# A change to a kernel

A Trainium2 kernel in raw Bass. Each change is traced through the code before it is run; then its result is given, and at the end why.

## The inputs

From the reference program:

~~~python
D_MODEL = 1024
BATCH = 1
SEQ = 512
DEPTH = 2
CHUNK = 64
N_MIXERS = 2
EPS = 1e-6
RET_HEADS = 4
RET_QK_DIM = D_MODEL // RET_HEADS
RET_V_DIM = 2 * D_MODEL // RET_HEADS
RET_QK_WIDTH = RET_HEADS * RET_QK_DIM
RET_WIDTH = RET_HEADS * RET_V_DIM
ROPE_BASE = 10000.0
ATT_HEADS = 16
ATT_HEAD_DIM = 2 * D_MODEL // ATT_HEADS
ATT_WIDTH = ATT_HEADS * ATT_HEAD_DIM
LEFT_CHUNKS = 8
BAND = (LEFT_CHUNKS + 1) * CHUNK
MAX_REL = 2 * CHUNK
N_RET_LAYERS = (DEPTH + 1) // 2
N_ATT_LAYERS = DEPTH // 2
DEPTH_2 = 1
D_MIX = 1024
GDN_HEADS = 4
GDN_HEAD_DIM = 128
GDN_WIDTH = 512
GDN_CONV = 4
GDN_CHUNK = 64
DSA_HEADS = 4
DSA_HEAD_DIM = 64
DSA_WIDTH = 256
DSA_Q_RANK = 256
DSA_KV_RANK = 128
IDX_HEADS = 4
IDX_DIM = 64
DSA_TOPK_MAX = 256
Q_BLOCK = 128
CONV_CH = 256
CONV_WIDTH = 31
MEM_LEN = 256
XA_HEADS = 4
XA_HEAD_DIM = 128
XA_WIDTH = 512
D_FF = 4 * D_MODEL
N_IN = 3 * GDN_WIDTH + GDN_WIDTH + 2 * GDN_HEADS + DSA_Q_RANK + DSA_KV_RANK + IDX_DIM + IDX_HEADS + 2 * CONV_CH
def setup_inputs(seed=0):
    out = dict(first_inputs(seed))
    for name, value in second_inputs(seed + 1).items():
        if name != "x":
            out[name + "_2"] = value
    return out
def setup_inputs(seed=0):
    import zlib
    import numpy as np
    out = dict(_drawn_inputs(seed))
    spreads = {}
    factors = {'att_q_g': 6.611,
     'att_k_g': 7.118,
     'norm_mix_2': 3.734,
     'gdn_norm_2': 8.0,
     'dsa_q_norm_2': 8.0,
     'dsa_k_norm_2': 8.0,
     'conv_dw_b_2': 6.028,
     'conv_ln_g_2': 28.724,
     'conv_ln_b_2': 22.474,
     'norm_mem_2': 8.0,
     'norm_cross_2': 8.0,
     'xa_q_norm_2': 8.0,
     'xa_k_norm_2': 8.0,
     'norm_mlp_2': 12.751}
    for name, (base, spread) in spreads.items():
        noise = np.random.default_rng([zlib.crc32(name.encode()), seed]).standard_normal(out[name].shape)
        drawn = base * np.exp(spread * noise) if base else spread * noise
        out[name] = __import__('jax').numpy.asarray(drawn.astype(out[name].dtype))
    for name, factor in factors.items():
        out[name] = (out[name] * factor).astype(out[name].dtype)
    return out
~~~

## The kernel

This version passes the check below. Parts that the changes do not touch are left out, as marked.

~~~python
from contextlib import ExitStack
import numpy as np
import concourse.bass as bass
from concourse import mybir
ALU = mybir.AluOpType
ACT = mybir.ActivationFunctionType
AX = mybir.AxisListType
F32 = mybir.dt.float32
F32R = mybir.dt.float32r
I32 = mybir.dt.int32
P = 128
D = 1024
S = 512
KT = D // P
NT = S // P
# ... lines 16 to 20 left out
GH, GD = 4, 128
# ... lines 22 to 24 left out
MEM = 256
# ... lines 26 to 28 left out
RING = 4
# ... lines 30 to 68 left out
    def done(self, name=None):
        self.count += 1
        if name is not None:
            self.marks[name] = (self.count, self.loop)
        return self.sem, 1
# ... lines 74 to 80 left out
    def at(self, name, i=None):
        value, loop = self.known.get(name, (1, None))
        if loop is None:
            return self.sem, value
        per, start, first = self.known["loop " + loop]
        return self.sem, (i - first) * per + value
# ... lines 87 to 95 left out
def build(nc, ins, out, known):
    ctx = ExitStack()
    with ctx:
        def sb(name, shape, dt=F32, where=ctx):
            return where.enter_context(nc.sbuf_tensor(name, shape, dt))
        def sem(name):
            return ctx.enter_context(nc.semaphore(name))
# ... lines 103 to 114 left out
        xT = sb("xT", [P, KT, S])
# ... lines 116 to 120 left out
        goz = nc.alloc_sbuf_tensor_at("gdn_o_gated", [P, NT, GH, P], F32, offset=nc.sbuf_base - 2 * KT * S * 4)
# ... lines 122 to 124 left out
        wh = sb("wh", [P, RING, KT, P], F32R)
        wl = sb("wl", [P, RING, KT, P], F32R)
        ident = const[:, 0:P]
# ... lines 128 to 133 left out
        acc = [ctx.enter_context(nc.psum_tensor(f"acc{b}", [P, S], F32)) for b in range(2)]
        sc = [ctx.enter_context(nc.psum_tensor(f"sc{b}", [P, S], F32)) for b in range(2)]
        ob = [ctx.enter_context(nc.psum_tensor(f"ob{b}", [P, S], F32)) for b in range(2)]
        st = ctx.enter_context(nc.psum_tensor("st", [P, S], F32))
        bc = ctx.enter_context(nc.psum_tensor("bc", [P, S], F32))
        raw_full = [sem(f"raw_full{s}") for s in range(RING)]
        high_done = sem("high_done")
        split_done = sem("split_done")
        unit_used = sem("unit_used")
# ... lines 143 to 145 left out
        decay_in, bias_in, mem_in = sem("decay_in"), [sem("bias_in0"), sem("bias_in1")], sem("mem_in")
# ... lines 147 to 151 left out
        PE = Steps(sem("tensor_steps"), known.get("PE", {}))
        AC = Steps(sem("scalar_steps"), known.get("AC", {}))
        V = Steps(sem("vector_steps"), known.get("V", {}))
# ... lines 155 to 159 left out
        def at(name, shape, offset, dt=F32):
            size = 4
            for n in shape[1:]:
                size *= n
            assert offset + size <= REGION, (name, offset + size)
            return nc.alloc_sbuf_tensor_at(name, shape, dt, offset=region + offset)
# ... lines 166 to 170 left out
        ADA_PART = [(1, 0), (1, 4), (0, 0), (0, 4)]
# ... lines 172 to 199 left out
        Mh = at("Mh", [P, KT, S], 0, F32R)
        Ml = at("Ml", [P, KT, S], 16 * KB, F32R)
# ... lines 202 to 245 left out
        m_tok = at("mem_tok", [P, 2, D], 32 * KB)
        mT = at("mem_t", [P, KT, MEM], 40 * KB)
# ... lines 248 to 269 left out
        MIX_COLUMN = {"gate": 2764, "u": 2508, "cq": 2056, "ckv": 2312, "q": 0, "k": 512, "v": 1024, "z": 1536}
# ... lines 271 to 287 left out
        U = {}
# ... lines 289 to 293 left out
        def rows(w, k0, k1, c0, n=P):
            return w[k0 * P:k1 * P, bass.ds(c0, n)].rearrange("(k p) n -> p k n", p=P)
        def product(e, bank, u, c, rhs_high, rhs_low, start=True, stop=True, k1=KT, inputs=None, late=None, hook=None):
            s = c % RING
            e.wait_ge(split_done, u + 1)
            for k in range(k1):
                if inputs is not None:
                    e.wait_ge(*V.at(f"{inputs}h{k}"))
                if late is not None and late[0] == k:
                    e.wait_ge(*late[1])
                e.matmul(bank[:, :], wh[:, s, k, :], rhs_high(k), start=(start and k == 0), stop=False)
                e.matmul(bank[:, :], wh[:, s, k, :], rhs_low(k), start=False, stop=False)
                last = e.matmul(bank[:, :], wl[:, s, k, :], rhs_high(k), start=False,
                                stop=(stop and k == k1 - 1))
                if k == k1 - 1:
                    last.then_inc(unit_used, 1)
                if hook is not None:
                    hook(k)
        def feat(e, bank, u, c, inputs=None):
            product(e, bank, u, c, lambda k: hh[:, k, :], lambda k: hl[:, k, :], inputs=inputs)
        def pair(e, u, c, inputs=None, free=None, high=None, low=None, hooks={}):
# ... lines 315 to 318 left out
            for n, (b, k) in enumerate(order):
                s = (c + b) % RING
                if n in hooks:
                    hooks[n]()
                if k == 0:
                    e.wait_ge(split_done, u + b + 1)
# ... lines 325 to 328 left out
                e.matmul(acc[b][:, :], wh[:, s, k, :], high[:, k, :], start=(k == 0), stop=False)
                e.matmul(acc[b][:, :], wh[:, s, k, :], low[:, k, :], start=False, stop=False)
                last = e.matmul(acc[b][:, :], wl[:, s, k, :], high[:, k, :], start=False, stop=(k == KT - 1))
                if k == KT - 1:
                    last.then_inc(unit_used, 1)
        def tok(e, u, c, tag, free, lh=hh, ll=hl, tiles=NT, between=None, banks=acc):
            s = c % RING
            assert s % 2 == 0
            e.wait_ge(split_done, u + 2)
            for t in range(tiles):
# ... lines 339 to 341 left out
                for k in range(KT):
                    h, l = lh[:, k, t * P:(t + 1) * P], ll[:, k, t * P:(t + 1) * P]
                    e.matmul(o, h, wh[:, s:s + 2, k, :], start=(k == 0), stop=False)
                    e.matmul(o, h, wl[:, s:s + 2, k, :], start=False, stop=False)
                    last = e.matmul(o, l, wh[:, s:s + 2, k, :], start=False, stop=(k == KT - 1))
                if t == tiles - 1:
                    last.then_inc(unit_used, 2)
# ... lines 349 to 352 left out
        def columns(e, x, c0, start, stop, name=None, n=NT, parts=P, of=None):
            for t in range(n):
                last = e.matmul(st[:, c0 + t:c0 + t + 1], x[:, t * P:(t + 1) * P],
# ... lines 356 to 360 left out
        def turned_squares(e, x, bank, name):
            for t in range(NT):
                last = e.transpose(bank[:, t * P:(t + 1) * P], x[:, t * P:(t + 1) * P], ident)
            last.then_inc(*PE.done(name))
        def step(e, ins, steps, name=None):
            ins.then_inc(*steps.done(name))
            e.wait_ge(*steps.last())
        def rsqrt(e, n, scale, name=None, c0=0):
            step(e, e.tensor_scalar(rs[:, 1, 0:n], st[:, c0:c0 + n], scale, EPS, ALU.mult, ALU.add), V)
# ... lines 370 to 380 left out
        def spread(e, name, n=NT, c0=0, bank=None):
            for t in range(n):
                last = e.transpose((bc if bank is None else bank)[:, t * P:(t + 1) * P],
                                   rs[:, 0, c0 + t:c0 + t + 1].to_broadcast([P, P]), ident)
            last.then_inc(*PE.done(name))
        def squares(e, tag, ready, xin=None, n=S):
            for k in range(KT):
# ... lines 388 to 390 left out
                e.activation(sq[:, k % 2, 0:n], (xT if xin is None else xin)[:, k, :], ACT.Square)\
# ... lines 392 to 400 left out
        def norm_spread(e, tag, nt=NT):
            e.wait_ge(*V.at(f"{tag}root"))
            spread(e, f"{tag}bc", nt)
# ... lines 404 to 406 left out
        def norm_vector(e, tag, g, bias=None, xin=None, normed=None, hhi=None, hlo=None, n=S):
            xin, normed, hhi, hlo = (xT, hn, hh, hl) if xin is None else (xin, normed, hhi, hlo)
# ... lines 409 to 433 left out
        def out_squares(e, tag, turns, tiles, before=None):
            with e.Fori(0, turns) as i:
# ... lines 436 to 438 left out
                for b in range(tiles):
                    e.wait_ge(*V.at(f"{tag}x{b}", i))
                    e.activation(sq[:, b % 2, :].unsqueeze(1), xT[:, bass.ds(i * tiles + b, 1), :], ACT.Square)\
                     .then_inc(*AC.done(f"{tag}sq{b}"))
                AC.leave(turns)
        def add_squares(e, tag, b, i):
            e.wait_ge(*AC.at(f"{tag}sq{b}", i))
            e.wait_ge(*V.last())
            e.tensor_tensor(dg[:, :], dg[:, :], sq[:, b % 2, :], ALU.add).then_inc(*V.done(f"{tag}ss{b}"))
        def flat_high(e, tag, name, j, g):
            e.wait_ge(*V.at(f"{name}x{j}"))
# ... lines 450 to 456 stand in the diff
                                   op0=ALU.mult, op1=ALU.subtract).then_inc(*V.done(f"{tag}h{j}"))
        def out_tensor(e, tag, free, ready, gaps=None, between=None):
            c = U[tag]
            def turn(i):
                for half in range(2):
                    for b in range(2):
                        if half == 0:
# ... lines 464 to 466 left out
                        product(e, ob[b], c + i * 4 + 2 * half + b, c + 2 * half + b,
# ... lines 468 to 479 left out
        def out_vector(e, tag, gate, between=None, sums=True):
# ... lines 481 to 483 left out
            with e.Fori(0, KT // 2) as i:
                V.enter(tag, i)
                for b in range(2):
                    x = xT[:, bass.ds(i * 2 + b, 1), :]
                    p = acc[b][:, :].unsqueeze(1)
                    e.wait_ge(unit_used, c + i * 4 + b + 3)
# ... lines 490 to 513 left out
        def _(e):
            def load(u, c, turn, src, k1=KT, n=P, col=0, k0=0):
                s = c % RING
                if c >= RING or not isinstance(turn, int):
                    e.wait_ge(split_done, u - RING + 1)
                e.dma_start(raw[:, s, k0:k1, col:col + n], src).then_inc(raw_full[s], 16)
            for t in range(NT):
                e.dma_start(x_tok[:, t, :], ins["x"][0, t * P:(t + 1) * P, :]).then_inc(x_in[t], 16)
            def load_ada0(n):
                part, k0 = ADA_PART[n]
                for j in range(KT // 2):
                    e.dma_start(ada_w0[n][:, 2 * j:2 * j + 2, :],
                                rows(ins["ada_w"][0], 2 * j, 2 * j + 2, part * D + k0 * P, S)).then_inc(ada_in[n][j], 16)
            load_ada0(0)
            load_ada0(1)
            w = ins["ret_w_in"][0]
# ... lines 530 to 543 left out
            for k in range(KT):
                e.dma_start(ada_g0[:, k, :], ins["ada_w"][0, k * P:(k + 1) * P, 2 * D:3 * D]).then_inc(gate_in[k], 16)
# ... lines 546 to 548 left out
            def load_out(name, w, r0=0):
                with e.Fori(0, KT // 2) as i:
                    for j in range(4):
                        c = U[name] + j
                        k0 = r0 + 8 * (j // 2)
                        load(c + i * 4, c, i, rows(w, k0, k0 + 8, (i * 2 + j % 2) * P))
            load_out("ret_out", ins["ret_w_out"][0])
            w1 = ins["att_w_in"][0]
# ... lines 557 to 560 left out
            load_out("att_out", ins["att_w_out"][0])
            wm = ins["w_in_2"][0]
            for p, (name, j) in enumerate(MIX):
                u = U["mix"] + p
                if name == "small":
                    load(u, u, 0, rows(ins["w_small"], 0, KT, 0))
                else:
                    c0 = MIX_COLUMN[name] + j * P
                    load(u, u, 0, wm[:, c0:c0 + P].rearrange("(k p) n -> p k n", p=P))
            def load_flat(name, w, k1, turns):
                with e.Fori(0, turns) as i:
                    for j in range(4):
                        c = U[name] + j
                        load(c + i * 4, c, i, rows(w, 0, k1, (i * 4 + j) * P), k1=k1)
            load_flat("mix_out", ins["w_out_2"][0], KT, 2)
            load_flat("xa_k", ins["xa_wkv_2"][0], KT, 1)
            load_flat("xa_q", ins["xa_wq_2"][0], KT, 1)
            load_flat("xa_v", ins["xa_wkv_2"][0][:, XH * XD:], KT, 1)
            load_flat("xa_out", ins["xa_wo_2"][0], 4, 2)
            for half in range(2):
                w = ins["mlp_w1_2"][0][:, half * 2048:(half + 1) * 2048]
                load_flat(f"mlp_in{half}", w, KT, 4)
                load_out(f"mlp_out{half}", ins["mlp_w2_2"][0], 16 * half)
            PARTS = [(0, 2), (2, 4), (4, 6), (6, 7), (7, 8)]
            for k0, k1 in PARTS:
                e.wait_ge(*AC.at(f"outc{k1 - 1}"))
                e.dma_start(out.rearrange("b (t p) d -> p (b t) d", p=P)[:, :, k0 * P:k1 * P],
                            x_tok[:, :, k0 * P:k1 * P]).then_inc(out_done, 16)
            e.wait_ge(out_done, 16 * len(PARTS))
        @block.gpsimd
        def _(e):
            def split(s, turn, k1=KT):
                u = turn * RING + s
                e.wait_ge(raw_full[s], turn * 16 + 16)
                if not isinstance(turn, int):
                    e.wait_ge(unit_used, u - RING + 1)
                    e.sem_inc(slot_free, 1)
                e.tensor_scalar(wh[:, s, 0:k1, :], raw[:, s, 0:k1, :], 1.0, 1.0, ALU.mult, ALU.mult).then_inc(high_done, 1)
                e.wait_ge(high_done, u + 1)
                for k0 in range(0, k1, KT // 2):
                    low = e.tensor_tensor(wl[:, s, k0:k0 + KT // 2, :], raw[:, s, k0:k0 + KT // 2, :],
                                          wh[:, s, k0:k0 + KT // 2, :].bitcast(F32), ALU.subtract)
                low.then_inc(split_done, 1)
# ... lines 604 to 611 left out
            def split_high(u):
                s = u % RING
                e.wait_ge(raw_full[s], u // RING * 16 + 16)
                e.wait_ge(unit_used, u - RING + 1)
                e.sem_inc(slot_free, 1)
                e.tensor_scalar(wh[:, s, :, :], raw[:, s, :, :], 1.0, 1.0, ALU.mult, ALU.mult).then_inc(high_done, 1)
            def split_low(u, half):
                s, k0 = u % RING, half * KT // 2
# ... lines 620 to 622 left out
                if half:
                    low.then_inc(split_done, 1)
# ... lines 625 to 651 left out
            e.wait_ge(unit_used, U["mix"] + len(MIX))
# ... lines 653 to 671 left out
        def _(e):
            count_from(e, AC)
            e.dma_start(small[:, :], ins["small"]).then_inc(small_in, 16)
            e.dma_start(const[:, :], ins["const"]).then_inc(const_in, 16)
            e.dma_start(pos[:, :], ins["positions"].to_broadcast([P, S])).then_inc(pos_in, 16)
# ... lines 677 to 691 left out
            e.dma_start(dec[:, :], ins["decay"][0]).then_inc(decay_in, 16)
            e.dma_start(glev[:, :, :], ins["levels"].rearrange("p (l n) -> p l n", l=LEVELS)).then_inc(levels_in, 16)
# ... lines 694 to 702 left out
            with e.Fori(0, RH) as i:
# ... lines 704 to 706 left out
                for j, dst in enumerate((q_[:, 0, :], q_[:, 1, :], k_[:, 0, :], k_[:, 1, :])):
                    e.wait_ge(unit_used, c + j + 1)
                    e.activation(dst, (acc + ob)[j][:, :], ACT.Copy).then_inc(*AC.done(f"r_qk{j}"))
                for n in range(2):
                    for b in range(2):
                        if b == 0:
                            e.wait_ge(*PE.at(f"r_v{n}", i))
                        else:
                            e.wait_ge(unit_used, c + 6 + 2 * n)
# ... lines 716 to 718 left out
                def gate(n):
                    e.wait_ge(unit_used, c + 9 + n)
# ... lines 721 to 741 left out
            def load_ada1(k):
                if k >= 2:
                    e.wait_ge(*V.at(f"ada1sum{k - 2}"))
                e.dma_start(ada_w1[:, k % 2, :], ins["ada_w"][1, k * P:(k + 1) * P, :]).then_inc(ada1_in[k % 2], 16)
            def ret_out_square(n):
# ... lines 747 to 749 left out
                e.activation(sq[:, n % 2, :], xT[:, n, :], ACT.Square).then_inc(*AC.done(f"ret_outsq{n}"))
# ... lines 751 to 767 left out
            def att_evict(i, t, j):
                c = U["att"] + i * 8
                dst = (aq, ak)[j // 2][:, j % 2, :]
                e.wait_ge(unit_used, c + j + 1)
# ... lines 772 to 792 left out
            def att_value(i, t, b):
                c = U["att"] + i * 8
                e.wait_ge(*(PE.at(f"{t}v", i) if b == 0 else (unit_used, c + 6)))
# ... lines 796 to 799 left out
            def att_gate(i, t, h):
                e.wait_ge(unit_used, U["att"] + i * 8 + 7 + h)
# ... lines 802 to 843 left out
            for n in range(KT):
# ... lines 845 to 847 left out
                e.activation(sq[:, n % 2, :], xT[:, n, :], ACT.Square).then_inc(*AC.done(f"att_outsq{n}"))
                e.activation(ph[:, n, :], xT[:, n, :], ACT.Copy, scale=sm("norm_mix", n, 1)).then_inc(*AC.done(f"nphi{n}"))
            e.dma_start(wqb[:, :, :], ins["dsa_w_qb_2"][0].rearrange("(k p) n -> p k n", p=P)).then_inc(dsa_w_in, 16)
            e.dma_start(wqi[:, :, :], ins["dsa_w_qi_2"][0].rearrange("(k p) n -> p k n", p=P)).then_inc(dsa_w_in, 16)
# ... lines 852 to 854 left out
            def mix_evict(p):
                name, j = MIX[p]
                x = acc[p % 2]
                e.wait_ge(*(V.at(f"nms{p}") if p < 2 else (unit_used, U["mix"] + p + 1)))
# ... lines 859 to 918 left out
            for p in range(len(MIX)):
# ... lines 920 to 922 left out
                if p == 1:
                    for k in range(3, KT):
                        mix_high(k)
                    for a, b in ((0, 0), (DD, 0), (2 * DD, DD)):
                        e.dma_start(wkvb[:, a:a + DD], ins["dsa_w_kvb_2"][0][:, b:b + DD]).then_inc(dsa_w_in, 16)
# ... lines 928 to 997 left out
            for j in range(2):
                e.wait_ge(*V.at(f"c_y{j}"))
                e.activation(Mh[:, 6 + j, :], co[:, j, :], ACT.Copy, scale=0.5).then_inc(*AC.done(f"c_hi{j}"))
# ... lines 1001 to 1023 left out
            def dsa_high(g):
                e.wait_ge(*PE.at(f"d_o{g}"))
                e.activation(Mh[:, 4 + g, :], bc[:, :], ACT.Copy).then_inc(*AC.done(f"d_hi{g}"))
            for n in range(SLOTS + 2):
# ... lines 1028 to 1032 left out
                if 1 <= n <= SLOTS:
# ... lines 1034 to 1036 left out
                    e.activation(gX[:, (n - 1) % 2, :, :], heads(sc[(n - 1) % 2]), ACT.Copy)\
# ... lines 1038 to 1058 left out
                    if t == 1:
                        e.wait_ge(*V.at("g_z3"))
                    e.activation(gwT[:, t, :, :], heads(ob[t % 2]), ACT.Copy, scale=-1.0).then_inc(*AC.done(f"g_wc{t}"))
            for t in range(NT):
                e.wait_ge(*PE.at(f"g_vn{t}"))
                e.activation(gvn[:, t % 2, :, :], heads(sc[t % 2]), ACT.Copy).then_inc(*AC.done(f"g_vnc{t}"))
                e.wait_ge(*PE.at(f"g_o{t}"))
                if t >= 2:
# ... lines 1067 to 1085 stand in the diff
            for j in range(KT):
                flat_high(e, "nx", "mix_out", j, "norm_cross")
                if j >= 2:
                    e.wait_ge(*V.at(f"mix_outss{j - 2}"))
                e.activation(sq[:, j % 2, :], xT[:, j, :], ACT.Square).then_inc(*AC.done(f"mix_outsq{j}"))
                if 1 <= j <= 4:
                    memory_out(2 * j - 2)
                    memory_out(2 * j - 1)
# ... lines 1094 to 1096 left out
            for h in range(XH):
                e.wait_ge(unit_used, U["xa_k"] + 1 + h)
                e.wait_ge(*(PE.at(f"x_cols{h + 2}") if h >= 2 else V.at(f"mix_outss{KT - 2 + h}")))
                e.activation(sq[:, h % 2, 0:MEM], ob[h % 2][:, 0:MEM], ACT.Square).then_inc(*AC.done(f"x_sq{h + 4}"))
                e.activation(xk[:, h, :], ob[h % 2][:, 0:MEM], ACT.Copy).then_inc(*AC.done(f"x_k{h}"))
            def cross_values(j):
                e.wait_ge(unit_used, U["xa_v"] + 2 + 2 * j)
                e.activation(xv[:, :, j * 256:(j + 1) * 256], acc[j][:, :].rearrange("p (t n) -> p t n", t=2),
                             ACT.Copy).then_inc(*AC.done(f"x_v{j}"))
            def cross_query(h):
                e.wait_ge(unit_used, U["xa_q"] + 1 + h)
# ... lines 1108 to 1124 left out
            for h in range(XH):
# ... lines 1126 to 1131 left out
                e.activation(Mh[:, h, :], ob[h % 2][:, :], ACT.Copy).then_inc(*AC.done(f"x_hi{h}"))
            for j in range(KT):
                flat_high(e, "nf", "xa_out", j, "norm_mlp")
                e.activation(fsq[:, j, :], xT[:, j, :], ACT.Square).then_inc(*AC.done(f"nfsq{j}"))
            for half in range(2):
                if half:
                    e.wait_ge(*PE.at("nfbc"))
                    e.activation(fscale[:, :], bc[:, :], ACT.Copy).then_inc(*AC.done("nfscale"))
                    e.wait_ge(unit_used, U["mlp_out0"] + 16)
                with e.Fori(0, 4) as i:
                    AC.enter(f"mlp{half}_scalar", i)
                    for j in range(4):
                        b = j % 2
                        e.wait_ge(unit_used, U[f"mlp_in{half}"] + j + 1 + i * 4)
# ... lines 1146 to 1156 left out
        def _(e):
            count_from(e, PE)
            e.wait_ge(const_in, 16)
            for t in range(NT):
                e.wait_ge(x_in[t], 16)
                for half in range(2):
                    if t >= 1:
                        e.wait_ge(*AC.at(f"x{2 * t + half - 2}"))
                    for k in range(4):
                        last = e.transpose(ob[half][:, k * P:(k + 1) * P],
                                           x_tok[:, t, (4 * half + k) * P:(4 * half + k + 1) * P], ident)
                    last.then_inc(*PE.done(f"x{2 * t + half}"))
            def ada_part(n):
                if n >= 2:
                    e.wait_ge(*V.at(f"mod0{n - 2}"))
                for k in range(KT):
                    if k % 2 == 0:
                        e.wait_ge(ada_in[n][k // 2], 16)
                    last = e.matmul(sc[n % 2][:, :], cond[:, 0, k:k + 1].to_broadcast([P, P]), ada_w0[n][:, k, :],
# ... lines 1176 to 1182 left out
            with e.Fori(0, RH) as i:
# ... lines 1184 to 1192 left out
                for n in range(NT):
                    if n >= 2:
                        e.wait_ge(*V.at(f"r_s{n - 2}", i))
                    for d in range(2):
                        last = e.matmul(sc[n % 2][:, 0:(NT - n) * P], k_[:, d, n * P:(n + 1) * P],
# ... lines 1198 to 1220 left out
                spread(e, "r_bc")
# ... lines 1222 to 1255 left out
            def att_scores(i, t, h, n):
# ... lines 1257 to 1263 left out
                e.matmul(sc[n % 2][:, 0:(n + 1) * P], aq[:, h, n * P:(n + 1) * P], ak[:, h, 0:(n + 1) * P],
                         start=True, stop=True).then_inc(*PE.done(f"{t}sc{h}{n}"))
# ... lines 1266 to 1320 left out
            def att_vg(i, t):
# ... lines 1322 to 1331 left out
                e.wait_ge(*V.at(f"{t}k0", i))
# ... lines 1333 to 1495 left out
            for p in range(len(MIX)):
# ... lines 1497 to 1537 left out
                if p == 21:
                    e.wait_ge(*V.at("g_roots"))
                    spread(e, "c_bc", c0=32)
# ... lines 1541 to 1562 left out
            def dsa_transposes(g, h, part):
# ... lines 1564 to 1566 left out
                else:
                    e.wait_ge(*(V.at("d_lo0") if g else AC.at("g_vb3")))
                a = 0
                for n in range(*TURNED[part]):
                    for m in range(n, NT):
                        last = e.transpose(bc[:, a:a + P], dS[:, h, QOFF[m] + n * P:QOFF[m] + (n + 1) * P], ident)
# ... lines 1573 to 1581 left out
            def inverse_back(n):
                e.wait_ge(*(V.at(f"g_TT{n - 4}") if n >= 4 else G.at(f"g_TT0{n}")))
                e.wait_ge(*(AC.at(f"g_Tc{n - 2}") if n >= 2 else V.at(f"g_QKT{n + 2}")))
                for h in range(GH):
                    last = e.transpose(ob[n % 2][:, h * P:(h + 1) * P], gTT[:, n % NT, h, :], ident)
                last.then_inc(*PE.done(f"g_T{n}"))
            def inverse_left(n):
# ... lines 1589 to 1591 left out
                for h in range(GH):
                    last = e.matmul(sc[n % 2][:, h * P:(h + 1) * P], gMT[:, n % 2, h, :], gT[:, n % 2, h, :],
# ... lines 1594 to 1621 left out
            def scan_values(t):
# ... lines 1623 to 1627 left out
                for h in range(GH):
                    last = e.matmul(sc[t % 2][:, h * P:(h + 1) * P], gTT[:, t, h, :], gvtok[:, t, h, :],
# ... lines 1630 to 1632 left out
            def scan_correction(t):
                e.wait_ge(*V.at(f"g_S{t - 1}"))
                e.wait_ge(*AC.at(f"g_wc{t}"))
                for h in range(GH):
                    last = e.matmul(sc[t % 2][:, h * P:(h + 1) * P], gwT[:, t, h, :], gst[(t - 1) % 2][:, h, :],
# ... lines 1638 to 1664 left out
                    o = ob[t % 2][:, h * P:(h + 1) * P]
                    last = e.matmul(o, gvn[:, t % 2, h, :], gQKT[:, t, h, :], start=True, stop=(t == 0))
                    if t:
                        last = e.matmul(o, gst[(t - 1) % 2][:, h, :], gqkv[:, h, t * P:(t + 1) * P], start=False, stop=True)
                last.then_inc(*PE.done(f"g_o{t}"))
            def scan_squares(t):
                e.wait_ge(*AC.at(f"g_osq{t}"))
                for h in range(GH):
# ... lines 1673 to 1684 stand in the diff
                if t + 2 < NT:
                    scan_values(t + 2)
                if t:
# ... lines 1688 to 1722 stand in the diff
                if k == 0:
                    e.wait_ge(mem_in, 16)
# ... lines 1725 to 1731 stand in the diff
                    memory_turned(2 * j)
                    memory_turned(2 * j + 1)
                if j == 3:
                    norm_spread(e, "nk", 2)
# ... lines 1736 to 1742 stand in the diff
                        e.wait_ge(*V.at(f"nkh{k}"))
                    o = ob[h % 2][:, 0:MEM]
                    e.matmul(o, wh[:, u % RING, k, :], mh[:, k, :], start=(k == 0), stop=False)
                    e.matmul(o, wh[:, u % RING, k, :], ml[:, k, :], start=False, stop=False)
                    last = e.matmul(o, wl[:, u % RING, k, :], mh[:, k, :], start=False, stop=(k == KT - 1))
                last.then_inc(unit_used, 1)
                if h:
# ... lines 1750 to 1754 left out
            pair(e, U["xa_q"], U["xa_q"], "nx", [V.at(f"mix_outx{KT - 2 + b}") for b in range(2)],
# ... lines 1756 to 1758 left out
            for h in range(XH):
                spread(e, f"x_bc{h}", 2, c0=16 + 2 * h, bank=(bc, ob[0], ob[1], sc[1])[h])
# ... lines 1761 to 1764 left out
            def cross_scores(h):
                if h == 0:
                    e.wait_ge(*V.at(f"x_kn{XH - 1}"))
                for n in range(2):
                    if h:
                        e.wait_ge(*V.at(f"x_s{h - 1}{n}"))
                    for t in range(2 * n, 2 * n + 2):
                        last = e.matmul(sc[n][:, (t % 2) * MEM:(t % 2 + 1) * MEM], xq[:, h, t * P:(t + 1) * P],
# ... lines 1773 to 1784 left out
            for h in range(XH):
# ... lines 1786 to 1791 left out
                for n in range(2):
                    if h:
                        e.wait_ge(*AC.at(f"x_ptc{h - 1}{n}"))
                    for t in range(NT):
                        last = e.transpose(bankx[n][:, t * P:(t + 1) * P], xS[:, h, t, n * P:(n + 1) * P], ident)
# ... lines 1797 to 1805 left out
            def turned(k):
# ... lines 1807 to 1809 left out
                for t in range(NT):
                    last = e.transpose(acc[k % 2][:, t * P:(t + 1) * P], xT[:, k, t * P:(t + 1) * P], ident)
# ... lines 1812 to 1835 left out
        def _(e):
# ... lines 1837 to 1867 left out
            def ada_part(n):
                part, k0 = ADA_PART[n]
                e.wait_ge(*PE.at(f"ada{n}"))
                picked = dg[:, :].rearrange("p (k n) -> p k n", k=4)
                step(e, e.tensor_tensor(picked, sc[n % 2][:, :].rearrange("p (k n) -> p k n", k=4),
                                        ident.unsqueeze(1).to_broadcast([P, 4, P]), ALU.mult), V)
                m = mod[:, 0, part, k0:k0 + 4]
                step(e, e.tensor_reduce(m, picked, AX.X, ALU.add), V)
                step(e, e.tensor_tensor(m, m, sm("ada_b0", part * KT + k0, 4), ALU.add), V, f"mod0{n}")
                if part == 1:
                    step(e, e.scalar_tensor_tensor(out=gain[:, 0, k0:k0 + 4], in0=m, scalar=1.0,
                                                   in1=sm("norm_g0", k0, 4), op0=ALU.add, op1=ALU.mult), V)
            def normed(k):
                e.scalar_tensor_tensor(out=hn[:, k, :], in0=xT[:, k, :], scalar=gain[:, 0, k:k + 1], in1=bc[:, :],
# ... lines 1882 to 1958 left out
            def ret_out_add(n):
                e.wait_ge(unit_used, U["ret_out"] + n // 2 * 4 + n % 2 + 3)
# ... lines 1961 to 1996 left out
            def att_scores(i, t, h, n):
                x = aS[:, h, QOFF[n]:QOFF[n] + (n + 1) * P]
                r = h * 4 + n
                e.wait_ge(*PE.at(f"{t}sc{h}{n}", i))
# ... lines 2001 to 2081 left out
            def att_out_add(n):
                e.wait_ge(unit_used, U["att_out"] + n // 2 * 4 + n % 2 + 3)
# ... lines 2084 to 2110 left out
            def mix_scaled(p):
                e.wait_ge(*V.at("nmscale"))
                e.wait_ge(unit_used, U["mix"] + p + 1)
# ... lines 2114 to 2137 left out
            def conv_tap(j, k):
                w_ = small[:, cw + j * CONVW + CONVW - 1 - k:cw + j * CONVW + CONVW - k]
                if k == 0:
                    e.wait_ge(*V.at(f"c_in{j}"))
                    e.tensor_scalar(co[:, j, :], sc[j][:, :], w_, None, ALU.mult).then_inc(*V.done(f"c_{k}{j}"))
# ... lines 2143 to 2207 left out
            def bank(x):
                return x[:, :].rearrange("p (h n) -> p h n", h=GH)
# ... lines 2210 to 2295 left out
            for t in range(NT):
                gdn_rows(t, "g_kk", sc + ob, gAT, "g_AT")
# ... lines 2298 to 2313 left out
            e.wait_ge(unit_used, U["mix"] + len(MIX))
            for t in (2, 3, 0, 1):
                gdn_rows(t, "g_kq", sc + ob, gQKT, "g_QKT")
# ... lines 2317 to 2347 left out
            def dsa_low(g):
                e.wait_ge(*AC.at(f"d_hi{g}"))
                e.tensor_tensor(Ml[:, 4 + g, :], bc[:, :], Mh[:, 4 + g, :].bitcast(F32), ALU.subtract)\
# ... lines 2351 to 2390 left out
            def gated(t):
                e.wait_ge(*PE.at(f"g_o{t}"))
                e.wait_ge(*AC.at(f"g_osq{t}"))
                e.tensor_tensor(goz[:, t, :, :], bank(ob[t % 2]), gz[:, :, t * P:(t + 1) * P], ALU.mult)\
                 .then_inc(*V.done(f"g_goz{t}"))
            def out_roots(t0, t1, name):
                a, n = 4 * t0, 4 * (t1 - t0)
                e.wait_ge(*PE.at(f"g_ocols{t1 - 1}"))
                x, y = rs[:, 1, a:a + n], rs[:, 0, a:a + n]
                step(e, e.tensor_tensor(x, st[:, a:a + n], gc[:, 13, a:a + n], ALU.mult), V)
                step(e, e.tensor_scalar(x, x, EPS, None, ALU.add), V)
                roots(e, a, n, None)
                step(e, e.tensor_tensor(y, y, gc[:, 12, a:a + n], ALU.mult), V, name)
# ... lines 2404 to 2410 stand in the diff
                                Mh[:, 0:GH, t * P:(t + 1) * P].bitcast(F32), ALU.subtract).then_inc(*V.done(f"g_lo{t}"))
            for t in range(NT - 1):
                e.wait_ge(*PE.at(f"g_U{t}"))
                if t == 0:
                    e.tensor_copy(gst[0][:, :, :], bank(acc[0])).then_inc(*V.done("g_S0"))
                else:
                    if t >= 2:
                        e.wait_ge(*PE.at(f"g_o{t - 1}"))
                    e.wait_ge(*V.at(f"g_S{t - 1}"))
                    for h in range(GH):
                        r = 4 * t + h
                        e.scalar_tensor_tensor(out=gst[t % 2][:, h, :], in0=gst[(t - 1) % 2][:, h, :],
# ... lines 2423 to 2434 stand in the diff
            low(2)
            low(3)
            def mix_out_sum(j):
                e.wait_ge(*AC.at(f"mix_outsq{j}"))
                if j == 0:
                    e.tensor_copy(dg[:, :], sq[:, 0, :]).then_inc(*V.done("mix_outss0"))
                else:
                    e.wait_ge(*V.at(f"mix_outss{j - 1}"))
                    e.tensor_tensor(dg[:, :], dg[:, :], sq[:, j % 2, :], ALU.add).then_inc(*V.done(f"mix_outss{j}"))
            def memory_normed(k):
                e.scalar_tensor_tensor(out=mn[:, k, :], in0=mT[:, k, :], scalar=sm("norm_mem", k, 1), in1=bc[:, 0:MEM],
# ... lines 2446 to 2449 left out
            for j in range(KT):
                flat_add(e, "mix_out", j)
# ... lines 2452 to 2469 left out
            for h in range(XH):
                e.wait_ge(*PE.at(f"x_bc{h}"))
                e.tensor_tensor(xk[:, h, :], xk[:, h, :], (bc, ob[0], ob[1], sc[1])[h][:, 0:MEM], ALU.mult)\
# ... lines 2473 to 2485 left out
            def cross_softmax(h):
                for t in range(NT):
                    e.wait_ge(*PE.at(f"x_sc{h}{t // 2}"))
                    r = 4 * h + t
                    e.tensor_scalar(xS[:, h, t, :], sc[t // 2][:, (t % 2) * MEM:(t % 2 + 1) * MEM],
# ... lines 2491 to 2496 left out
            def cross_low(h):
                e.wait_ge(*AC.at(f"x_hi{h}"))
                e.tensor_tensor(Ml[:, h, :], ob[h % 2][:, :], Mh[:, h, :].bitcast(F32), ALU.subtract)\
# ... lines 2500 to 2526 left out
            def mlp_out(half):
                c = U[f"mlp_out{half}"]
                with e.Fori(0, KT // 2) as i:
                    V.enter(f"mlp_out{half}", i)
                    for b in range(2):
                        x = xT[:, bass.ds(i * 2 + b, 1), :]
                        e.wait_ge(unit_used, c + i * 4 + b + 3)
# ... lines 2534 to 2556 left out
def constants():
# ... lines 2558 to 2563 left out
    put("ident", i == j)
# ... lines 2565 to 2610 left out
def program(nc, given):
    ins = {name: nc.dram_tensor(f"in_{name}", list(v.shape), mybir.dt.from_np(v.dtype), kind="ExternalInput").ap()
# ... lines 2613 to 2615 left out
def kernel(**inputs):
# ... lines 2617 to 2621 left out
    for _ in range(2):
        nc = bacc.Bacc("TRN2", target_bir_lowering=False, num_devices=1, dynamic_dma_scratch_size=1024)
        ins, out = program(nc, given)
# ... lines 2625 to 2627 left out
~~~

## The check

Each version is built for the chip and then run in the instruction-level simulator with its race detector on. The run must end, and the outputs must be finite and agree with the reference within bounds. A version can fail by a data race, a semaphore race, a deadlock, NaN or inf, wrong values, a read of memory that it has not written, or a refusal by the build. The simulator fills memory that was never written with NaN and refuses most reads of bytes that still belong to an earlier tile.

## Change 1, to the kernel above

~~~diff
--- before.py
+++ after.py
@@ -450,7 +450,8 @@
             e.activation(hh[:, j, :], xT[:, j, :], ACT.Copy, scale=sm(g, j, 1)).then_inc(*AC.done(f"{tag}hi{j}"))
         def flat_add(e, name, j):
             e.wait_ge(unit_used, U[name] + j + 1)
-            e.tensor_tensor(xT[:, j, :], acc[j % 2][:, :], xT[:, j, :], ALU.add).then_inc(*V.done(f"{name}x{j}"))
+            bank = (bc, acc[1], acc[0], ob[0], acc[1], acc[0], acc[1], acc[0])[j] if name == "mix_out" else acc[j % 2]
+            e.tensor_tensor(xT[:, j, :], bank[:, :], xT[:, j, :], ALU.add).then_inc(*V.done(f"{name}x{j}"))
         def flat_low(e, tag, j, g):
             e.wait_ge(*AC.at(f"{tag}hi{j}"))
             e.scalar_tensor_tensor(out=hl[:, j, :], in0=xT[:, j, :], scalar=sm(g, j, 1), in1=hh[:, j, :].bitcast(F32),
@@ -1067,19 +1068,20 @@
                     e.wait_ge(*PE.at(f"g_ocols{t - 2}"))
                 e.activation(sq[:, t % 2, :].rearrange("p (h n) -> p h n", h=GH), heads(ob[t % 2]), ACT.Square)\
                  .then_inc(*AC.done(f"g_osq{t}"))
-            for t in range(NT):
-                e.wait_ge(*V.at(f"g_y{t}"))
-                e.activation(Mh[:, 0:GH, t * P:(t + 1) * P], goz[:, t, :, :], ACT.Copy).then_inc(*AC.done(f"g_hi{t}"))
-            e.wait_ge(*V.at(f"g_lo{GH - 1}"))
-            e.dma_start(m_tok[:, :, :], ins["mem_2"].rearrange("b (t p) d -> p (b t) d", p=P)).then_inc(mem_in, 16)
+                if t == 2:
+                    e.wait_ge(*V.at("g_S2"))
+                    e.dma_start(m_tok[:, :, :], ins["mem_2"].rearrange("b (t p) d -> p (b t) d", p=P)).then_inc(mem_in, 16)
             def memory_out(k):
                 e.wait_ge(*PE.at(f"m{k}"))
-                e.activation(mT[:, k, :], ob[k % 2][:, 0:MEM], ACT.Copy).then_inc(*AC.done(f"m{k}"))
+                e.activation(mT[:, k, :], sc[k % 2][:, 0:MEM], ACT.Copy).then_inc(*AC.done(f"m{k}"))
             e.wait_ge(mem_in, 16)
             for n in range(2):
                 if n:
                     e.wait_ge(*AC.at("nkss0"))
                 e.activation(msq[:, :], m_tok[:, n, :], ACT.Square, accum_out=tc[:, n, 0:1]).then_inc(*AC.done(f"nkss{n}"))
+            for t in range(NT):
+                e.wait_ge(*V.at(f"g_y{t}"))
+                e.activation(Mh[:, 0:GH, t * P:(t + 1) * P], goz[:, t, :, :], ACT.Copy).then_inc(*AC.done(f"g_hi{t}"))
             def memory_high(k):
                 e.wait_ge(*V.at(f"nkt{k}"))
                 e.activation(mh[:, k, :], mn[:, k, :], ACT.Copy).then_inc(*AC.done(f"nkhi{k}"))
@@ -1673,12 +1675,34 @@
                     last = e.matmul(st[:, 4 * t + h:4 * t + h + 1], sq[:, t % 2, h * P:(h + 1) * P], ones[:, 0:1],
                                     start=True, stop=True)
                 last.then_inc(*PE.done(f"g_ocols{t}"))
+            mix_bank = [bc, acc[1], acc[0], ob[0], acc[1], acc[0], acc[1], acc[0]]
+            def mix_out_part(j, ks):
+                u = U["mix_out"] + j
+                for k in ks:
+                    if k == 4:
+                        e.wait_ge(split_done, u + 1)
+                        e.wait_ge(*V.at("d_lo1" if j == 0 else "d_lo0"))
+                    if k == 5:
+                        e.wait_ge(*V.at("d_lo1"))
+                    e.matmul(mix_bank[j][:, :], wh[:, u % RING, k, :], Mh[:, k, :], start=(k == 4), stop=False)
+                    e.matmul(mix_bank[j][:, :], wh[:, u % RING, k, :], Ml[:, k, :], start=False, stop=False)
+                    last = e.matmul(mix_bank[j][:, :], wl[:, u % RING, k, :], Mh[:, k, :], start=False, stop=(k == 3))
+                    if k == 3:
+                        last.then_inc(unit_used, 1)
             scan_values(0)
             scan_keys(1)
             scan_values(1)
             scan_keys(2)
             scan_keys(3)
             for t in range(NT):
+                if t == 0:
+                    mix_out_part(0, (4,))
+                if t == 1:
+                    mix_out_part(0, (6,))
+                if t == 2:
+                    mix_out_part(0, (7,))
+                if t == NT - 1:
+                    mix_out_part(0, (5,))
                 if t < NT - 1:
                     scan_update(t)
                 scan_out(t)
@@ -1688,35 +1712,32 @@
                     scan_squares(t - 1)
                 if t < NT - 1:
                     scan_correction(t + 1)
-            def mix_out_half(j, k0):
-                u = U["mix_out"] + j
-                if k0:
-                    e.wait_ge(split_done, u + 1)
-                    e.wait_ge(*V.at("d_lo1"))
-                for k in range(k0, k0 + 4):
-                    e.matmul(acc[j][:, :], wh[:, u % RING, k, :], Mh[:, k, :], start=(k == 4), stop=False)
-                    e.matmul(acc[j][:, :], wh[:, u % RING, k, :], Ml[:, k, :], start=False, stop=False)
-                    last = e.matmul(acc[j][:, :], wl[:, u % RING, k, :], Mh[:, k, :], start=False, stop=(k == 3))
-                if k0 == 0:
-                    last.then_inc(unit_used, 1)
-            mix_out_half(0, 4)
+            mix_out_part(1, (4,))
+            scan_squares(NT - 1)
+            mix_out_part(1, (5, 6, 7))
+            mix_out_part(2, (4,))
             for t in range(NT):
-                if t == 2:
-                    scan_squares(NT - 1)
-                    mix_out_half(1, 4)
-                e.wait_ge(*V.at("g_oroots0" if t < NT - 1 else "g_oroots1"))
+                e.wait_ge(*V.at("g_oroots"))
                 if t >= 2:
                     e.wait_ge(*V.at(f"g_y{t - 2}"))
-                spread(e, f"g_obc{t}", c0=4 * t, bank=(bc, sc[0])[t % 2])
+                spread(e, f"g_obc{t}", c0=4 * t, bank=sc[t % 2])
+                if t == 1:
+                    mix_out_part(2, (5,))
+                if t == 2:
+                    mix_out_part(2, (6,))
+            mix_out_part(2, (7,))
+            e.wait_ge(*V.at("g_goz2"))
+            mix_out_part(3, (4, 5, 6, 7))
             def out_flat(name, ready, k1, between=None):
                 e.wait_ge(*ready)
                 for j in range(KT):
-                    if j >= 2:
-                        e.wait_ge(*V.at(f"{name}x{j - 2}"))
-                    if name == "mix_out" and j < 2:
-                        mix_out_half(j, 0)
+                    if name == "mix_out" and j < 4:
+                        mix_out_part(j, range(4))
                     else:
-                        product(e, acc[j % 2], U[name] + j, U[name] + j, lambda k: Mh[:, k, :], lambda k: Ml[:, k, :], k1=k1)
+                        bank = acc[j % 2] if name != "mix_out" else mix_bank[j]
+                        if j >= 2:
+                            e.wait_ge(*V.at(f"{name}x{j - 3 if name == 'mix_out' and j < 6 else j - 2}"))
+                        product(e, bank, U[name] + j, U[name] + j, lambda k: Mh[:, k, :], lambda k: Ml[:, k, :], k1=k1)
                     if between is not None and j:
                         between(j - 1)
             def memory_turned(k):
@@ -1725,7 +1746,7 @@
                 if k >= 2:
                     e.wait_ge(*AC.at(f"m{k - 2}"))
                 for t in range(2):
-                    last = e.transpose(ob[k % 2][:, t * P:(t + 1) * P], m_tok[:, t, k * P:(k + 1) * P], ident)
+                    last = e.transpose(sc[k % 2][:, t * P:(t + 1) * P], m_tok[:, t, k * P:(k + 1) * P], ident)
                 last.then_inc(*PE.done(f"m{k}"))
             def memory_steps(j):
                 if j < 4:
@@ -1736,7 +1757,7 @@
             out_flat("mix_out", V.at(f"g_lo{GH - 1}"), KT, memory_steps)
             for h in range(XH):
                 u = U["xa_k"] + h
-                e.wait_ge(*AC.at(f"m{KT - 2 + h}" if h < 2 else f"x_k{h - 2}"))
+                e.wait_ge(*(V.at(f"mix_outx{3 if h == 0 else 4}") if h < 2 else AC.at(f"x_k{h - 2}")))
                 e.wait_ge(split_done, u + 1)
                 for k in range(KT):
                     if h == 0:
@@ -2404,7 +2425,7 @@
             def scaled(t):
                 e.wait_ge(*PE.at(f"g_obc{t}"))
                 e.scalar_tensor_tensor(out=goz[:, t, :, :], in0=goz[:, t, :, :], scalar=gc[:, 14, 0:1],
-                                       in1=bank((bc, sc[0])[t % 2]), op0=ALU.mult, op1=ALU.mult).then_inc(*V.done(f"g_y{t}"))
+                                       in1=bank(sc[t % 2]), op0=ALU.mult, op1=ALU.mult).then_inc(*V.done(f"g_y{t}"))
             def low(t):
                 e.wait_ge(*AC.at(f"g_hi{t}"))
                 e.tensor_tensor(Ml[:, 0:GH, t * P:(t + 1) * P], goz[:, t, :, :],
@@ -2423,12 +2444,11 @@
                                                scalar=gc[:, 9, r:r + 1], in1=acc[t % 2][:, h * P:(h + 1) * P],
                                                op0=ALU.mult, op1=ALU.add).then_inc(*V.done(f"g_S{t}"))
                 gated(t)
-            out_roots(0, NT - 1, "g_oroots0")
             gated(NT - 1)
+            out_roots(0, NT, "g_oroots")
             scaled(0)
             scaled(1)
             low(0)
-            out_roots(NT - 1, NT, "g_oroots1")
             scaled(2)
             low(1)
             scaled(3)
~~~

### Trace

1. Hunks in order.
 (a) `flat_add` reads a per-j bank list for "mix_out": bc, acc1, acc0, ob0, acc1, acc0, acc1, acc0.
 (b) Scalar: the `m_tok` DMA moves into the scan loop at t == 2, behind `g_S2`; the `msq` squares move ahead of the `g_hi` copies; the `g_lo3` wait goes; `memory_out` reads `sc` instead of `ob`.
 (c) Tensor: `mix_out_part` starts unit 0 in `bc` during the scan.
 (d) Units 1, 2, 3 start in acc[1], acc[0], ob[0] around the spreads; `g_obc` goes to `sc[t % 2]`; `out_flat` gets new waits.
 (e) `memory_turned` writes `sc[k % 2]`.
 (f) The first two `xa_k` heads wait on `mix_outx3` and `mix_outx4`.
 (g) Vector: `scaled` reads `sc[t % 2]`; one `out_roots(0, NT, "g_oroots")` follows `gated(3)`.

2. Are the two bank lists the same? `flat_add` and `mix_bank` agree for all eight j. For "xa_out" both sides keep `acc[j % 2]`.

3. Unit 0 in bc. At t == 0 it waits `split_done, u + 1` and `d_lo1`. The printed late readers of bc are `dsa_high` (scalar) and `dsa_low` (vector), and `dsa_low(1)` itself waits `d_hi1`, so `d_lo1` covers both. Between the parts, the printed scan matmuls use sc (`scan_values`, `scan_correction`), ob (`scan_out`) and st (`scan_squares`), and the state update is read from acc. None touches bc. The Trainium skill's PSUM page says a `first_mm` clears bits over its own whole bank, so another group's start in acc, sc, ob or st leaves bc's bits alone. The k order is 4, 6, 7, 5, then 0 to 3: start only at 4, stop at 3, one `unit_used` increment. Each k occurs once.

4. Do k = 6 and 7 have inputs ready? They have no wait of their own, but for j = 0 they come after the k = 4 wait on `d_lo1`. The removed `mix_out_half` relied on that same event for k 4 to 7. The writer of Mh 6 and 7 is printed (`c_hi{j}`), and it precedes `dsa_high` in scalar order; the lines writing Ml 6 and 7 are left out. The later units follow unit 0 on the same queue.

5. Can the early wait deadlock? At t = 0 the tensor queue needs `d_lo1` before `scan_update(0)`. `dsa_low` is defined ahead of the vector scan loop and its calls fall in left-out lines; the tensor work giving `d_o1` must precede the scan, because the old code waited for `d_lo1` right behind it. For the split, unit U+n uses the slot of U+n-4, and all mix units are used before this stage, so four mix_out units can be split without unit 0 finishing. The gpsimd lines 653 to 671 are left out; nothing printed ties them to the scan.

6. Units 1 and 2 in acc[1] and acc[0]. The last writes were the updates for t = 1 and t = 2, read when `g_S1` and `g_S2` are made. `scan_correction(2)` waits `g_S1` and `scan_correction(3)` waits `g_S2`, both on the tensor queue before the loop ends. Both banks are free.

7. Unit 3 in ob[0]. Its last content is `g_o2`, read by `g_osq2` and `gated(2)`. The new wait on `g_goz2` follows `gated(2)`, which itself waits `g_osq2`. That line closes it.

8. Spreads. For t = 0 and 1, sc[0] and sc[1] were last read by `g_vnc2` and `g_vnc3`. `g_oroots` needs `g_ocols3`, that needs `g_osq3`, and scalar issues that after `g_vnc3`; the counter only reaches `g_osq3` after the earlier increments. For t = 2, `g_y0` frees sc[0]; for t = 3, `g_y1` frees sc[1]. `scaled` reads the matching bank. In `out_roots`, a = 0 and n = 16, so rs, st, `gc[:,13]` and `gc[:,12]` use columns 0 to 15, which the two old calls covered together. `g_ocols3` covers all four groups of st. `roots` is left out.

9. Scan-loop cycle with the scalar wait on `g_S2`? At t = 2 scalar has issued `g_vnc2` and `g_osq2`, then waits. Vector's S2 needs `g_U2`, `g_o1` and `g_S1`, behind `gated(1)`, which needs `g_osq1`. None comes after the scalar wait. The tensor queue then passes `scan_correction(3)`, and scalar reaches `g_vnc3`. `scan_squares(3)` needs `g_osq3`, which needs only `g_ocols1`. No cycle is seen. Later, `g_hi0` needs `g_y0`, and `scaled(0)` and `scaled(1)` precede `low(0)` on vector, so that also moves.

10. `out_flat` for mix_out. j = 0 to 3 finish prepared banks after `g_lo3`. j = 4 in acc[1] waits x1 (j - 3), the reader of unit 1. j = 5 in acc[0] waits x2, the reader of unit 2. j = 6 waits x4 and j = 7 waits x5, the last users of their banks. Split of unit 4 needs `unit_used` U+1, given by unit 0's k == 3, earlier in the queue. Increments run in unit order, so `flat_add`'s thresholds hold.

11. bc is also taken by `norm_spread(e, "nk", 2)` in `memory_steps(3)`, called after j = 4. j = 4 waited for x1, which comes after x0 on vector, so unit 0 has been read. Closed by `j - 3`.

12. Memory transposes in sc. `memory_turned(0)` and `(1)` come after j = 1, past the wait for `g_lo3`; `g_lo3` follows `scaled(2)` and `scaled(3)` on vector. For k >= 2 the wait is `m{k - 2}`. The next printed sc writers, `x_bc3` into sc[1] and `cross_scores`, come after the `xa_k` products, whose h = 0 pass waits `nkh{k}` through k = 7. `mn` is made from `mT`, so m6 and m7 have been evicted.

13. `xa_k` heads: h = 0 writes ob[0] after `mix_outx3`, its reader. h = 1 writes ob[1], last read by `gated(3)`, long before x4. Both close.

14. SBUF reuse by the earlier `m_tok` DMA and `msq`. `m_tok` occupies bytes 32 to 40 KB of the region, past Mh and Ml. At `g_S2` the still-live buffers include gst, gvn, gQKT, gqkv, gwT for t = 3, gz and goz; the keys feeding `scan_update` are finished. `goz` is placed outside this region. Does one of the live ones share 32 to 40 KB, or share `msq` or `tc`? Their addresses are in left-out lines, so this stays open. `msq` is written after `g_osq3`, when `g_o3` is complete, leaving gz (read by `gated(3)`) and sq (read by `scan_squares(3)`) among the exposed reads. `mT`, `mn` and `mh` are not moved ahead of `g_lo3`, since `memory_out` needs `m0`.

15. Weighing. Every PSUM move closes on a printed wait, and no cycle was found. The riskiest new access is the `m_tok` DMA behind `g_S2`, with `msq` beside it; `e.wait_ge(*V.at("g_S2"))` orders it after the last state update, but the overlay addresses are not printed. The forecast is a pass; if it fails, a data race on those bytes is the likeliest first failure.

Verdict before the run: it passes the check (chance of passing: 77 in 100).

### Result

The version passed the check. It also gave the right result on a Trainium2 chip.

## Why change 1 passed

A near version failed with a data race:

~~~text
PsumBankConflict: PSUM bank conflict (core 0): PE WRITE(bc) and the earlier DVE READ(bc) both use PSUM bank 7, partitions 0-31, and nothing orders them: the earlier instruction is DVE instruction #1114 and engine PE is only synchronized with DVE instructions through #1113.
Prior Instruction I-10409 : DVE TensorTensor wait:S[scalar_steps]>=772 out=[dt.float32r@Ml_88_set+2560:[[4096, 128], [1, 512]]] in=[dt.float32@bc_set:[[512, 128], [1, 512]], dt.float32@Mh_87_set+2560:[[4096, 128], [1, 512]]] op=AluOpType.subtract  update:S[vector_steps]++1
[cut]
~~~

From that version to this one:

~~~diff
--- before.py
+++ after.py
@@ -1070,4 +1070,5 @@
                  .then_inc(*AC.done(f"g_osq{t}"))
                 if t == 2:
+                    e.wait_ge(*V.at("g_S2"))
                     e.dma_start(m_tok[:, :, :], ins["mem_2"].rearrange("b (t p) d -> p (b t) d", p=P)).then_inc(mem_in, 16)
             def memory_out(k):
@@ -1681,5 +1682,5 @@
                     if k == 4:
                         e.wait_ge(split_done, u + 1)
-                        e.wait_ge(*V.at("d_lo0"))
+                        e.wait_ge(*V.at("d_lo1" if j == 0 else "d_lo0"))
                     if k == 5:
                         e.wait_ge(*V.at("d_lo1"))
~~~

The place most easily broken is the first write of unit 0 into `bc`, now issued at t == 0 of the scan. `bc` still holds the second DSA output, read by `dsa_high(1)` and then `dsa_low(1)`. The line that holds is `e.wait_ge(*V.at("d_lo1" if j == 0 else "d_lo0"))`; `dsa_low` itself waits for `d_hi{g}`, so `d_lo1` covers both readers. Units 1 to 3 follow on the same tensor queue, so `d_lo0` is enough for them.

The near version waited for `d_lo0` at k == 4 and for `d_lo1` only at k == 5, which unit 0 reaches at t == NT - 1. Its message names DVE #1114, a subtract reading `bc` and writing `Ml` at +2560. 2560 / 512 = 5, so this is `Ml[:, 4 + g, :]` with g = 1, that is `dsa_low(1)`. PE was synchronized only through #1113. The PE instruction is not named; likely it is the k = 4 matmul.

The rule comes from the message, and the PSUM page agrees: two engines on one bank and quadrant must be ordered. In the kernel before the change, units 0 and 1 used `acc`, and the tensor queue had waited for `d_lo1` before any later spread wrote `bc`.

The trace in hindsight. The forecast was right. Step 3 decided it, closing `bc` with `d_lo1` and the wait on `d_hi1` inside `dsa_low`.

Step 9 is false in "which needs only `g_ocols1`": `g_osq3` also waits for `g_o3`, and the scalar queue first passes `g_S2` and `g_vn3`. The absence of a cycle stands.

Step 5's "must precede the scan, because the old code waited for `d_lo1` right behind it" is a guess: that wait only places `d_o1` before the scan's end. Steps 4, 5, 8 and 14 rest partly on left-out lines; in step 14 "`goz` is placed outside this region" has no printed region address. The pass settles, for the simulator, step 5's deadlock doubt and step 14's overlay race; the chip run showed a right result.

To carry over. When an accumulation is started earlier in a PSUM bank that another stage borrowed, check that its first matmul waits for the last reader of that bank, not just for the producer of its own operands.
